# Transformer block with attention, linear recurrence and a seven-product gated feed-forward

A Trainium2 kernel in Tile, and a series of changes to it. Each change is traced through the code, then its result is given.

The last stage projects tokens in blocks 2, 3, 0, 1, normalises them, and runs the feed-forward in two pairs of blocks with a seven-product scheme for 2 by 2 block matrices. Each fp32 operand is split into a high and a low part and multiplied as three TensorE products; `hidden` loops over 22 units, with accumulator `A` in `ps0` and `B` and `C` in `ps1`. `normed_block` is a generator of eight k steps, each of which transposes four `xns` pieces into a PSUM bank and scales the bank into an SBUF tile; for block 1 that tile goes to `s_h2` by DMA. Block 1's steps and the operand splits of `build` for pair 1 are issued between the products of pair 1's first unit and just after them. Tiles take their slots at first write in code order per tag and give them back after their last reader, and the build inserts the semaphores that order the engines.

## The inputs

The reference program's inputs, by name, type and shape:

~~~text
x: float32 [1, 2048, 1024]
c: float32 [1, 1024]
ctx: float32 [1, 256, 1024]
c_ctx: float32 [1024]
w_mod: float32 [1, 1024, 6144]
b_mod: float32 [1, 6144]
g_norm1: float32 [1, 1024]
w_in: float32 [1, 1024, 3328]
g_q: float32 [1, 64]
g_k: float32 [1, 64]
lb_raw: float32 [2, 2, 512]
g_hg: float32 [1, 128]
w_out: float32 [1, 1024, 1024]
g_norm2: float32 [1, 1024]
w_gu: float32 [1, 1024, 5632]
w_down: float32 [1, 2816, 1024]
g_final: float32 [1024]
~~~

## The kernel

This version passes the check below. Parts that the changes do not touch are left out, as marked.

~~~python
from contextlib import ExitStack
import numpy as np
import concourse.bass as bass
import concourse.tile as tile
from concourse import mybir
from concourse._compat import with_exitstack
F32 = mybir.dt.float32
F32R = mybir.dt.float32r
I32 = mybir.dt.int32
AF = mybir.ActivationFunctionType
ALU = mybir.AluOpType
AX = mybir.AxisListType
P = 128
D = 1024
KT = D // P
T = 2048
NC_TOK = 256
NTOK = T + NC_TOK
DFF = 2816
NFF = DFF // P
EPS = 1e-6
NH = 4
NCH = T // P
QSCALE = 128 ** -0.5
ASCALE = 64 ** -0.5
QE = 2
NEV = 5
SP = 1
SK = 3
PUMP = 3
LAG = 2
MLAG = 4
WL = 1, 3
P5M = False
WOV = (1, 3, 5, 7)
N_NT = 4
DVE_MOD = (2, 5)
N_S, N_T, N_H = 2, 2, 2
LIVE = 2
EV_DVE = (2, 5)
QI = WOE = "gpsimd"
LEFT = ("A11", "A12", "A22", "S1", "S2", "S3", "S4")
RIGHT = ("T1", "T2", "T3", "T4")
C_Q, C_K, C_HQ, C_I, C_FF, C_FB, C_G = 0, 512, 768, 1280, 1792, 2304, 2816
def rows_bcast(ap, n=P):
    return bass.AP(tensor=ap.tensor, offset=ap.offset, ap=[[0, n], [1, ap.size()]])
def strided(base, offset, dims):
    return bass.AP(
        tensor=base.tensor,
        offset=base.offset + offset,
        ap=[list(base.ap[0])] + [list(d) for d in dims],
    )
@with_exitstack
def block_kernel(ctx: ExitStack, tc: tile.TileContext, a: dict, out: bass.AP, dbg=None):
    nc = tc.nc
    PSUM = bass.MemoryType.PSUM
    f32v = lambda t: t.bitcast(F32)
    def pool(stack, name, bufs=1, space=None, side=None):
        kw = dict(name=name, bufs=bufs, reuse_waits="tile", side=side)
        if space is not None:
            kw["space"] = space
        return stack.enter_context(tc.tile_pool(**kw))
    def dram(name, shape):
        return tc.dram_tile(list(shape), F32, name=name)
# ... lines 65 to 79 left out
    NHF = NFF // 2
# ... lines 81 to 83 left out
    identr = cst.tile([P, P], F32R, name="identr")
    ident = f32v(identr)
    with ExitStack() as st:
        ident0 = pool(st, "id0").tile([P, P], F32, name="ident0")
        nc.sync.dma_start(ident0, a["k_ident"])
        nc.vector.tensor_copy(identr, ident0)
    mhalf = cst.tile([P, 16], F32, name="mhalf")
    nc.gpsimd.memset(mhalf, -0.5)
    modc = cst.tile([P, 6, KT], F32, name="modc")
    gcol = cst.tile([P, 2, KT], F32, name="gcol")
    lbc = cst.tile([P, 2, 8], F32, name="lbc")
    def rstd_from(sp, ss, n, width, name, eng=None):
        ms = sp.tile([P, width], F32, tag="ms", name=f"ms_{name}")
        (eng or nc.vector).tensor_scalar(ms, ss, 1.0 / n, EPS, op0=ALU.mult, op1=ALU.add)
        rs = sp.tile([P, width], F32, tag="rs", name=f"rs_{name}")
        nc.gpsimd.tensor_tensor(rs, ms, mhalf[:, :width], op=ALU.pow)
        return rs
    ones = cst.tile([P, 1], F32, name="ones")
    nc.gpsimd.memset(ones, 1.0)
    sc = cst.tile([P, KT, 2], F32, name="sc")
    seg = lambda r, c0: modrow[r, c0 * D:(c0 + 1) * D].rearrange("(k p) -> k p", p=P)
    w_mod_r = a["w_mod"][0].rearrange("(p k) c -> p k c", k=KT)
    def columns(sp, ps, name, srcs, dst, tag="rw"):
        n = sum(v.shape[0] for v in srcs)
        rw = sp.tile([P, 512], F32, tag=tag, name=f"rw_{name}", **({"bufs": QE} if tag == "qe" else {}))[:32, :P]
# ... lines 109 to 112 left out
        pt = ps.tile([P, 512], F32, tag="t", name=f"pt_{name}")
        nc.tensor.transpose(pt[:, :n], rw[:n], ident[:n, :n])
        nc.vector.tensor_copy(dst, pt[:, :n])
    with ExitStack() as st:
# ... lines 117 to 120 left out
        cc = sm.tile([P, KT, 2], F32, name="cc", bufs=1)
# ... lines 122 to 124 left out
        pcol = ps_m.tile([P, 2 * KT, 2], F32, name="pcol", bufs=1)
        bcol = sm.tile([P, 2 * KT], F32, name="bcol", bufs=1)
        columns(sm, ps_t, "b", [a["b_mod"][0, :2 * D].rearrange("(k p) -> k p", p=P)], bcol)
        for j in range(8):
            wm = wmp.tile([P, KT, 256], F32, tag="wm", name=f"wm{j}")
            nc.sync.dma_start(wm, w_mod_r[:, :, j * 256:(j + 1) * 256])
            if j in DVE_MOD:
                for r in range(2):
                    acc = sm.tile([P, 256], F32, tag="acc", name=f"acc{j}{r}")
# ... lines 134 to 141 left out
            pm = ps_m.tile([P, 512], F32, tag="mm", name=f"pm{j}", bufs=2)
# ... lines 143 to 145 left out
            bm = sm.tile([2, 256], F32, tag="bm2", name=f"bm2{j}")
# ... lines 147 to 160 left out
        lr = sm.tile([P, 2, 8], F32, name="lr", bufs=1)
        columns(sm, ps_t, "lb", [a["lb_raw"][l].rearrange("d (h p) -> (d h) p", p=P) for l in range(2)],
                lr.rearrange("p a k -> p (a k)"))
        lm = sm.tile([P, 8], F32, name="lm", bufs=1)
# ... lines 165 to 172 left out
    with ExitStack() as st:
        pool(st, "rowpad", side="right").tile([P, 96], F32, name="rowpad")
# ... lines 175 to 181 left out
        for b in (4, 3, 1, 2):
            hT[b] = [hTp.tile([P, KT, sizes[b]], F32R, name=f"hT{w}{b}") for w in "hl"]
# ... lines 184 to 188 left out
        def load_w(pieces):
            i = nchunk[0]
            nchunk[0] += 1
            ws = wst_p.tile([P, KT, 256], F32, tag="wst", name=f"ws{i}")
# ... lines 193 to 198 left out
            wh = wp.tile([P, KT, 256], F32R, tag="wh", name=f"wh{i}")
            wl = wp.tile([P, KT, 256], F32R, tag="wl", name=f"wl{i}")
# ... lines 201 to 210 left out
        with ExitStack() as p1:
            ps_x = pool(p1, "ps_x", 4, PSUM)
            xh = pool(p1, "xh", 2)
            for gr in list(range(1, NTOK // 256)) + [0]:
                if gr == 0:
                    xp.close()
                    hTc = pool(st, "hTc", side="right")
                    hT[0] = [hTc.tile([P, KT, 256], F32R, name=f"hT{w}0") for w in "hl"]
# ... lines 219 to 223 left out
                for j in range(2):
                    xt = (xpp if gr else xp2).tile([P, D], F32, tag="xt", name=f"xt{gr}_{j}")
                    nc.sync.dma_start(xt, src[j * P:(j + 1) * P, :])
                    if gr:
                        jk = xp2.tile([P, D], F32, tag="jk", name=f"jk{gr}_{j}")
                    else:
                        jk = hT[0][1][:, 4 * j:4 * j + 4, :].rearrange("p k t -> p (k t)")
                    ss = sm.tile([P, 1], F32, tag="ss", name=f"ss{gr}_{j}")
# ... lines 232 to 240 left out
                for kk in range(KT // 2):
                    pt = ps_x.tile([P, 512], F32, tag="t", name=f"xT{gr}_{kk}")
# ... lines 243 to 247 left out
                    hh = xh.tile([P, 512], F32, tag="h", name=f"h{gr}_{kk}")
# ... lines 249 to 266 left out
        ghg = qp.tile([P, P], F32, name="ghg")
        nc.sync.dma_start(ghg, rows_bcast(a["g_hg"]))
        gqk = qp.tile([P, 2, 64], F32, name="gqk")
# ... lines 270 to 272 left out
        def mod_chunk(j):
            wm = wst_p.tile([P, KT, 256], F32, tag="wst", name=f"wm{j}")
            nc.sync.dma_start(wm, w_mod_r[:, :, j * 256:(j + 1) * 256])
            yield
            acc = sm.tile([P, 256], F32, tag="macc", name=f"macc{j}", bufs=1)
# ... lines 278 to 283 left out
            pm = ps_t.tile([P, 512], F32, tag="t", name=f"pm{j}")
# ... lines 285 to 291 left out
        def mm_cols(pm, w, b, c0):
            n = sizes[b]
            for k in range(KT):
                for i, (wi, hi) in enumerate(((0, 0), (0, 1), (1, 0))):
                    nc.tensor.matmul(pm[:, :n], w[wi][:, k, c0:c0 + P], hT[b][hi][:, k, :],
                                     start=(k == 0 and i == 0), stop=(k == KT - 1 and i == 2))
        def mm_rows(pm, w, b, j):
            for k in range(KT):
                for i, (wi, hi) in enumerate(((0, 0), (1, 0), (0, 1))):
                    nc.tensor.matmul(pm, hT[b][hi][:, k, j * P:(j + 1) * P], w[wi][:, k, :],
                                     start=(k == 0 and i == 0), stop=(k == KT - 1 and i == 2))
        def jobs_hq(c, w):
            for b in range(1, 5):
                for j in range(2):
                    pm = ps_mm.tile([P, 512], F32, tag="mm", name=f"hq{c}{b}{j}")
                    mm_cols(pm, w, b, j * P)
                    for u in range(2):
                        e = ev.tile([P, 256], F32, tag="ev", name=f"hqe{c}{b}{j}{u}")
# ... lines 310 to 313 left out
        def jobs_f(h, w):
            t0 = 0
            for b, n in enumerate(sizes):
                ft = evF.tile([P, 512, 2], F32, tag="ft", name=f"ft{h}{b}")
                for d in range(2):
                    pm = ps_mm.tile([P, 512], F32, tag="mm", name=f"f{h}{b}{d}")
# ... lines 320 to 328 left out
        def tiles_of(ctx_too):
            t = 0
            for b, n in enumerate(sizes):
                for j in range(n // P):
                    if b or ctx_too:
                        yield b, j, t
                    t += 1
        def jobs_i(c, w):
            for b, j, t in tiles_of(True):
                pm = ps_mm.tile([P, 512], F32, tag="mm", name=f"i{c}_{t}")
                mm_rows(pm[:, :256], w, b, j)
                e = ev.tile([P, 256], F32, tag="ev", name=f"ie{c}_{t}")
                nc.scalar.activation(e[:, :256], pm[:, :256], AF.Copy)
                nc.sync.dma_start(s_i[c][t * P:(t + 1) * P, :], e[:, :256])
                yield
        def jobs_g(c, w):
            for b, j, t in tiles_of(False):
                pm = ps_mm.tile([P, 512], F32, tag="mm", name=f"g{c}_{t}")
                mm_rows(pm[:, :256], w, b, j)
                e = ev.tile([P, 256], F32, tag="ev", name=f"ge{c}_{t}")
# ... lines 349 to 353 left out
        def jobs_q(c, w):
            for b, j, t in tiles_of(False):
                pm = ps_mm.tile([P, 512], F32, tag="mm", name=f"q{c}_{t}")
                mm_rows(pm[:, :256], w, b, j)
                e = ev.tile([P, 256], F32, tag="ev", name=f"qe{c}_{t}")
# ... lines 359 to 361 left out
        def jobs_kv(_, w):
            tiles = list(tiles_of(True))
            for b, j, t in tiles[2:] + tiles[:2]:
                pm = ps_mm.tile([P, 512], F32, tag="mm", name=f"kv_{t}")
                mm_rows(pm[:, :256], w, b, j)
                e = ev.tile([P, 256], F32, tag="ev", name=f"kve_{t}")
# ... lines 368 to 371 left out
        def qk_side(t, c):
# ... lines 373 to 377 left out
            e = qp.tile([P, 512], F32, tag="qe", name=f"e{name}", bufs=QE)
# ... lines 379 to 381 left out
            if lt is not None:
                cs = sm.tile([P, 2, 64], F32, tag="cs", name=f"cs{name}", bufs=2)
# ... lines 384 to 387 left out
            ss = sm.tile([P, 4], F32, tag="ss4", name=f"ss{name}")
# ... lines 389 to 409 left out
            if isq:
                sk = qp.tile([P, 512], F32R, tag="sk", name=f"s{name}", bufs=SK)
# ... lines 412 to 415 left out
                pt = ps_q.tile([P, 512], F32R, tag="pq", name=f"p{name}")
# ... lines 417 to 425 left out
            else:
                sf = qp.tile([P, 512], F32R, tag="sk", name=f"s{name}", bufs=SK)
# ... lines 428 to 432 left out
                pt = ps_q.tile([P, 512], F32R, tag="pq", name=f"p{name}")
# ... lines 434 to 440 left out
        def first_maxima():
            k0, kq = (w_pools[(len(steps) - 2) % 2].tile([P, KT, 256], F32R, tag=t, name=f"early{t}")
# ... lines 443 to 448 left out
            small = sm.tile([P, 256], F32, tag="macc", name="small", bufs=1)
            mn = small[:, :20].rearrange("p (h k) -> p h k", k=5)
            bank = lambda c: ps_q.tile([P, 512], F32R, tag="pq", name=f"mxfirst{c}").bitcast(F32)
# ... lines 452 to 468 left out
            pm = ps_q.tile([P, 512], F32R, tag="pq", name="pnfirst").bitcast(F32)
# ... lines 470 to 537 left out
    with ExitStack() as st:
# ... lines 539 to 553 left out
        mask = hc.tile([P, 7, P], I32, name="mask")
        class Unit:
            def __init__(self, h, u):
                self.h, self.u = h, u
                self.n = 256 if u == 0 else 512
                self.nch = self.n // P
                self.t0 = 0 if u == 0 else 256 + (u - 1) * 512
                self.lv = 0
                self.kt = [None, None]
            def load(self):
                h, u, n = self.h, self.u, self.n
                self.F = up.tile([P, 512, 2], F32, tag="F", name=f"F{h}{u}", bufs=1)
                nc.sync.dma_start(self.F[:, :n, :].rearrange("p t d -> p (t d)"),
                                  s_f[h][:, self.t0 * 2:(self.t0 + n) * 2])
                if u:
                    self.q = up.tile([P, 512], F32, tag="q", name=f"q{h}{u}", bufs=1)
                    nc.sync.dma_start(self.q, s_hq[h][:, (u - 1) * 512:u * 512])
            def prepare(self):
                h, u, n, F = self.h, self.u, self.n, self.F
                M = up.tile([P, 512], F32, tag="M", name=f"M{h}{u}_0", bufs=4)
                C = up.tile([P, 512], F32, tag="C", name=f"C{h}{u}_0", bufs=4)
# ... lines 575 to 580 left out
                if u:
                    self.A = kp.tile([P, 512], F32, tag="A", name=f"A{h}{u}", bufs=6)
                    self.Q = kp.tile([P, 2, 512], F32, tag="Q", name=f"Q{h}{u}", bufs=6)
                    self.kk = up.tile([P, 512], F32, tag="o", name=f"kk{h}{u}", bufs=2)
# ... lines 585 to 587 left out
            def diagonal(self):
                pa = ps_h.tile([P, 512], F32, tag="h", name=f"pd{self.h}{self.u}")
                for c in range(self.nch):
                    cs = slice(c * P, (c + 1) * P)
                    nc.tensor.matmul(pa[:, cs], self.kk[:, cs], self.q[:, cs], start=True, stop=True)
                nc.scalar.activation(self.A, pa, AF.Copy)
# ... lines 594 to 604 left out
            def level(self, pa=None):
# ... lines 606 to 613 left out
                M2 = up.tile([P, 512], F32, tag="M", name=f"M{h}{u}_{lv + 1}", bufs=4)
                C2 = up.tile([P, 512], F32, tag="C", name=f"C{h}{u}_{lv + 1}", bufs=4)
# ... lines 616 to 634 left out
                T2 = up.tile([P, nb // 2, 2], F32, tag=f"T{lv}", name=f"T{h}{u}_{lv}",
# ... lines 636 to 640 left out
            def keys(self, d):
                h, u = self.h, self.u
                pk = ps_h.tile([P, 512], F32, tag="h", name=f"pk{h}{u}{d}")
# ... lines 644 to 646 left out
                kt = kp.tile([P, 512], F32, tag="kb", name=f"kb{h}{u}", bufs=5) if d else \
                    up.tile([P, 512], F32, tag="kt", name=f"kt{h}{u}", bufs=3)
                nc.scalar.activation(kt[:, :self.n], pk[:, :self.n], AF.Copy)
                self.kt[d] = kt
            def forward(self, V, S):
                ps = ps_h.tile([P, 512], F32, tag="h", name=f"psf{self.h}{self.u}")
# ... lines 653 to 662 left out
            def backward(self, V):
                ps = ps_h.tile([P, 512], F32, tag="h", name=f"psb{self.h}{self.u}")
                for c in range(self.nch):
                    nc.tensor.matmul(ps[:, c * P:(c + 1) * P], self.kt[1][:, c * P:(c + 1) * P],
                                     V[:, self.t0 // P + c, :], start=True, stop=True)
                return ps.rearrange("p (c v) -> p c v", v=P)
        class Readout:
            def __init__(self, h, V, S, units, ctx):
                self.h, self.V, self.S, self.units, self.ctx = h, V, S, units, ctx
                self.states = {}
            def context(self):
                ps = self.ctx.backward(self.V)
                c = smh.tile([P, P], F32, tag="Sc", name=f"Sc{self.h}", bufs=2)
                nc.scalar.activation(c, ps[:, 0, :], AF.Copy)
                self.state(15, ps[:, 1, :], self.ctx.T[:, 0, 1:2], c)
            def state(self, g, x, coef, add):
                t = self.states[g] = smh.tile([P, P], F32, tag="Sb", name=f"Sb{self.h}_{g}", bufs=8)
                nc.vector.scalar_tensor_tensor(t, x, coef, add, op0=ALU.mult, op1=ALU.add)
            def chain(self, u):
                ps = self.units[u].backward(self.V)
                for c in range(3, -1, -1):
                    g = (u - 1) * 4 + c
                    if g:
                        self.state(g - 1, self.states[g], self.units[u].T[:, c, 1:2], ps[:, c, :])
            def output(self, u):
                h, A, Q = self.h, self.units[u].A, self.units[u].Q
                po = self.po = ps_h.tile([P, 512], F32, tag="h", name=f"po{h}{u}")
# ... lines 690 to 695 left out
                o = self.o = up.tile([P, 512], F32, tag="o", name=f"o{h}{u}", bufs=2)
                nc.scalar.activation(o, po, AF.Square)
                ss = smh.tile([P, 4], F32, tag="ss4", name=f"sso{h}{u}")
# ... lines 699 to 701 left out
                self.gt = up.tile([P, 4, P], F32, tag="gt", name=f"gt{h}{u}", bufs=1)
                nc.sync.dma_start(self.gt, s_g[h // 2][(u - 1) * 512:u * 512, (h % 2) * P:(h % 2 + 1) * P]
                                  .rearrange("(c p) v -> p c v", p=P))
            def store(self, u):
                o3 = self.o.rearrange("p (c v) -> p c v", v=P)
                nc.vector.tensor_tensor(o3, self.po.rearrange("p (c v) -> p c v", v=P),
                                        self.rs[:, :, None].to_broadcast([P, 4, P]), op=ALU.mult)
                nc.gpsimd.tensor_tensor(o3, o3, self.gt, op=ALU.mult)
                nc.sync.dma_start(s_hg[self.h][(u - 1) * 512:u * 512].rearrange("(c p) v -> p c v", p=P), o3)
        class Recurrence:
# ... lines 712 to 737 left out
            def at(self, r, j, f, *args):
                assert (r, j) not in self.plan
                self.plan[r, j] = f, args
            def values(self, h):
                self.V[h] = hp.tile([P, NTOK // P, P], F32, tag="V", name=f"V{h}", bufs=2)
                nc.sync.dma_start(self.V[h], s_i[h // 2][:, (h % 2) * P:(h % 2 + 1) * P]
                                  .rearrange("(t p) v -> p t v", p=P))
# ... lines 745 to 753 left out
            def close(self, n, d):
                self.made[n].keys(d)
            def close_context(self, h, d):
                self.ctx[h].keys(d)
            def forward_context(self, h):
                self.S[h] = hp.tile([P, NTOK // P + 1, P], F32, tag="S", name=f"S{h}")
                self.ctx[h].forward(self.V[h], self.S[h])
            def forward(self, n):
                self.made[n].forward(self.V[n // 4], self.S[n // 4])
            def readout(self, h):
                self.heads[h] = Readout(h, self.V[h], self.S[h],
                                        {u: self.made[4 * h + u - 1] for u in range(1, 5)}, self.ctx[h])
                self.heads[h].context()
            def chain(self, h, u):
                self.heads[h].chain(u)
            def output(self, h, u):
                self.heads[h].output(u)
                self.late = self.heads[h], u
# ... lines 772 to 796 left out
            def flush(self):
                if self.late is not None:
                    self.late[0].store(self.late[1])
                    self.late = None
            def round(self):
# ... lines 802 to 804 left out
                pa = ps_h.tile([P, 512], F32, tag="h", name=f"pa{live[0][1].h}{live[0][1].u}{live[0][1].lv}")
# ... lines 806 to 813 left out
        NKT = NTOK // P
        BATCH = 6
        LAGT = 3
        class Item:
            def __init__(self, n, qt, g):
                self.n, self.qt, self.g = n, qt, g
                self.nm = f"{qt}_{g}"
                self.pairs, self.sums, self.av = {}, {}, None
            def load(self):
                self.qa = qpl.tile([P, 512], F32R, tag="qa", name=f"qa{self.nm}", bufs=3)
                src = s_q[self.g][self.qt]
                for dup in range(2):
                    nc.sync.dma_start(f32v(self.qa[dup * 64:(dup + 1) * 64, :]),
                                      src[0].rearrange("d h x -> d (h x)"))
            def load_low(self):
                self.qb = QB[self.n % 2]
                nc.sync.dma_start(f32v(self.qb[:64, :]), s_q[self.g][self.qt, 1].rearrange("d h x -> d (h x)"))
            def chunk(self, c):
                if c == 0:
                    self.mn = sm.tile([P, 4, 5], F32, tag="mn", name=f"mn{self.nm}")
                s = ps_mx.tile([P, 512], F32, tag="x", name=f"mx{self.nm}_{c}")
                K = KS[self.g]
# ... lines 836 to 847 left out
                if c == 17:
                    self.neg = sm.tile([P, 4], F32, tag="neg", name=f"neg{self.nm}")
                    nc.vector.tensor_reduce(self.neg, self.mn, axis=AX.X, op=ALU.min)
            def maxima(self):
                pm = ps_h.tile([P, 512], F32, tag="h", name=f"pn{self.nm}")
                nc.tensor.transpose(pm[:4, :P], self.neg, ident)
                mr = sm.tile([4, P], F32R, tag="mr", name=f"mr{self.nm}", bufs=2)
                nc.scalar.activation(mr, pm[:4, :P], AF.Copy)
                for h in range(4):
                    nc.sync.dma_start(f32v(self.qb[64:65, h * P:(h + 1) * P]), f32v(mr[h:h + 1, :]))
            def scores(self, k):
                nm = f"{self.nm}_{k}"
                p = k // 2
                if k % 2 == 0:
                    self.pairs[p] = pp.tile([P, 1024], F32, tag="p", name=f"p{self.nm}_{p}")
                s = ps_st.tile([P, 512], F32, tag="s", name=f"s{nm}")
# ... lines 864 to 871 left out
            def add(self, p):
                t = self.sums[p // 3] = op.tile([P, 1024], F32, tag="ps", name=f"ps{self.nm}_{p}")
                nc.gpsimd.tensor_tensor(t, self.pairs[p - 1], self.pairs[p], op=ALU.add)
            def products(self, k0):
                if k0 == 0:
                    self.av = ps_av.tile([P, 512], F32, tag="av", name=f"av{self.nm}")
# ... lines 878 to 884 left out
                b = k0 // BATCH
                for n, t in enumerate((self.sums.pop(b), self.pairs[3 * b + 2])):
                    for o in range(0, 1024, 512):
                        for i in range(4):
# ... lines 889 to 891 left out
            def drain(self):
                self.ot = op.tile([P, 256], F32, tag="ot", name=f"ot{self.nm}")
                nc.scalar.activation(self.ot, self.av[:, :256], AF.Copy)
                self.li = op.tile([P, P], F32, tag="li", name=f"li{self.nm}")
                nc.vector.reciprocal(self.li, self.av[:, 256:384])
            def finish(self, ps, tag):
                pb = ps.tile([P, 512], F32, tag=tag, name=f"pb{self.nm}")
                for e in range(2):
                    nc.tensor.matmul(pb[:, e * P:(e + 1) * P], pick[:, e, :], self.li, start=True, stop=True)
                oo = op.tile([P, 256], F32, tag="oo", name=f"oo{self.nm}")
# ... lines 902 to 904 left out
        KS = [kvp.tile([P, NTOK], F32R, name=f"K{g}") for g in range(2)]
        KB = [kvp.tile([P, NTOK // 3], F32R, name=f"KB{r}") for r in range(3)]
        VS = kvp.tile([P, NKT, P], F32, name="VS")
        QB = [qpl.tile([P, 512], F32R, name=f"qb{i}") for i in range(2)]
        one32 = kvp.tile([P, 32], F32, name="one32")
        nc.gpsimd.memset(one32, 1.0)
        pick = kvp.tile([P, 2, P], F32, name="pick")
# ... lines 912 to 917 left out
        def load_kb(g, r):
            n = NTOK // 3
            nc.sync.dma_start(f32v(KB[r][:64, :]), s_k[g][:64, r * n:(r + 1) * n])
# ... lines 921 to 923 left out
        NIT = len(items)
# ... lines 925 to 929 left out
        STEPS = {0: [(0, 0)], 1: [(0, 1)], 3: [(0, 2)], 4: [(0, 3)], 6: [(0, 4)], 7: [(0, 5)],
# ... lines 931 to 943 left out
        for x in range(-6, 0):
            for n, c in chunks.pop(x):
                items[n].chunk(c)
        pending = []
        wait = 0
        outputs = {k for k, (f, _) in rec.plan.items() if f == rec.output}
        for x in range(NKT * NIT + 1):
            n, k = divmod(x, NKT)
            item = items[n] if n < NIT else None
            if item is None:
# ... lines 954 to 960 left out
                p5 = ctx.enter_context(ExitStack())
                ep = pool(p5, "ep", 3)
                wop = pool(p5, "wop")
                wo = [[wop.tile([P, D], F32R, name=f"wo{w}{k}") for w in "hl"] for k in range(KT)]
                gate1 = wop.tile([P, D], F32, name="gate1")
# ... lines 966 to 969 left out
                for k in range(KT):
                    ws = wsp.tile([P, D], F32, tag="ws", name=f"wos{k}")
# ... lines 972 to 977 left out
                def mix_token(t):
                    rw = slice(t * P, (t + 1) * P)
                    mx = mp.tile([P, D], F32, tag="mix", name=f"mix{t}")
# ... lines 981 to 985 left out
                    mh = mp.tile([P, KT, P], F32R, tag="mh", name=f"mh{t}")
                    ml = mp.tile([P, KT, P], F32R, tag="ml", name=f"ml{t}")
                    pt = ps_mt.tile([P, 512], F32, tag="t", name=f"mt{t}")
                    for i in range(4):
                        nc.tensor.transpose(pt[:, i * P:(i + 1) * P], mx[:, 512 + i * P:512 + (i + 1) * P], ident)
                    for kk, (src, eng) in enumerate(((mx[:, :512], nc.gpsimd), (pt, nc.vector))):
                        pv = src.rearrange("p (k t) -> p k t", t=P)
                        nc.scalar.activation(mh[:, kk * 4:kk * 4 + 4, :], pv, AF.Copy)
# ... lines 994 to 1012 left out
            if k == 3 and n:
                items[n - 1].drain()
            for m, c in chunks.pop(x, ()):
                items[m].chunk(c)
            if rec.late is not None:
# ... lines 1018 to 1021 left out
            for hr, j in STEPS.get(k, ()):
# ... lines 1023 to 1028 left out
                if j != 5:
                    next(rec.beside, 0)
                else:
                    made = rec.round()
# ... lines 1033 to 1037 left out
            if k % BATCH == LAGT - 1:
                made = [m for m in pending]
                pending.clear()
                for m in made:
                    next(m, 0)
                y = x - LAGT + 1 - BATCH
                if y >= 0:
                    items[y // NKT].products(y % NKT)
                for m in made:
                    next(m, 0)
    with ExitStack() as st:
        sm = pool(st, "smf", 4, side="right")
        pool(st, "padf", side="right").tile([P, 32], F32, name="padf")
        vA = pool(st, "vA", 8 * KT // 2, side="right")
        tmp = pool(st, "tmp", 10, side="right")
        ps0 = pool(st, "ps0", 4, PSUM, "right")
        t512 = lambda n: tmp.tile([P, 512], F32, tag="x", name=n)
        KH = KT // 2
        raw, V = {}, {}
        serial = [0]
        def slot(pl, dt=F32R):
            serial[0] += 1
            return pl.tile([P, 512], dt, tag="x", name=f"x{serial[0]}")
        def parts(name, src, eng, ph, pl):
            hi, lo = slot(ph), slot(pl)
            nc.scalar.activation(hi, src, AF.Copy)
            eng.tensor_tensor(lo, src, f32v(hi), op=ALU.subtract)
            v = V.setdefault(name, ([], []))
            v[0].append(hi)
            v[1].append(lo)
        def project_token(t):
            rw = slice(t * P, (t + 1) * P)
            mh, ml = mixed.pop(t)
            xn = [t512(f"xn{t}{hf}") for hf in range(2)]
            x1 = mp.tile([P, D], F32, tag="x1", name=f"x1_{t}")
            ss = sm.tile([P, 2], F32, tag="ss2", name=f"ss2_{t}")
# ... lines 1074 to 1076 left out
            for hf in range(2):
                cs = slice(hf * 512, (hf + 1) * 512)
                py = ps_y.tile([P, 512], F32, tag="y", name=f"y{t}_{hf}")
# ... lines 1080 to 1089 left out
            s1 = sm.tile([P, 1], F32, tag="ss", name=f"ss1_{t}")
# ... lines 1091 to 1095 left out
        def normed_block(blk, xns):
            tb = blk % 2
            for k in range(KT):
                pt = (ps1 if blk == 1 else ps0).tile([P, 512], F32, tag="b", name=f"nt{blk}_{k}")
                for j in range(4):
                    o = k % 4 * P
                    nc.tensor.transpose(pt[:, j * P:(j + 1) * P], xns[j][k // 4][:, o:o + P], ident)
                r, kr = divmod(k, KT // 2)
                x = slot(vA if blk >= 2 else ep if blk == 0 else spare["x"], F32)
                if blk == 1 and k % 2:
                    nc.scalar.activation(x, pt, AF.Identity, scale=modc[:, 4, k:k + 1], bias=modc[:, 5, k:k + 1])
                else:
                    nc.vector.tensor_scalar(x, pt, modc[:, 4, k:k + 1], modc[:, 5, k:k + 1],
                                            op0=ALU.mult, op1=ALU.add)
                if blk < 2:
                    nc.sync.dma_start(s_h2[blk][:, k, :], x)
                else:
                    raw[r, tb, kr] = x
                if blk == 2:
                    parts(("B11", "B21")[r], x, nc.vector if k % 2 else nc.gpsimd, vA, vA)
                if k % 2:
                    yield
        def early_sums():
            for (r, tb), (r0, tb0), (r1, tb1) in (((0, 0), (0, 1), (0, 0)), ((0, 1), (1, 1), (0, 1))):
                for k in range(KH):
                    nc.vector.tensor_tensor(raw[r, tb, k], raw[r0, tb0, k], raw[r1, tb1, k], op=ALU.subtract)
                yield
        spare = {}
        before = iter(())
        early = iter(())
        for blk in (2, 3, 0, 1):
            xns = []
            for j in range(4):
                xns.append(project_token(blk * 4 + j))
                if j < 2:
                    next(before, 0)
                    next(before, 0)
                else:
                    next(early, 0)
            before = normed_block(blk, xns)
            if blk == 3:
                early = early_sums()
        p5.close()
        wraw = pool(st, "wraw", 2, side="right")
        vB = pool(st, "vB", 6 * KH, side="right")
        ps1 = pool(st, "ps1", 4, PSUM, "right")
        bank = lambda n, p: p.tile([P, 512], F32, tag="b", name=n)
        def build(pair):
            def diff(x, y):
                t = t512(f"d{serial[0]}_{len(V)}")
                nc.vector.tensor_tensor(t, x, y, op=ALU.subtract)
                return t
            if pair == 0:
                V.clear()
                for tb in range(2):
                    for k in range(KT):
                        x = raw[k // KH, tb, k % KH] = slot(vA, F32)
                        nc.sync.dma_start(x, s_h2[tb][:, k, :])
                    yield
                for r, n in enumerate(("B11", "B21")):
                    for k in range(KH):
                        parts(n, raw[r, 0, k], nc.vector, vA, vA)
                    yield
                for _ in early_sums():
                    yield
            T1 = [raw.pop((0, 0, k)) for k in range(KH)]
            for t in T1:
                parts("T1", t, nc.vector, vB, vB)
            yield
            T2 = T1
            for k, t in enumerate(T1):
                nc.vector.tensor_tensor(t, raw[1, 1, k], t, op=ALU.subtract)
            for t in T2:
                parts("T2", t, nc.vector, vB, vB)
            yield
            for k in range(KH):
                parts("B22", raw.pop((1, 1, k)), nc.vector, vB, vB)
            yield
            T4 = [diff(raw.pop((1, 0, k)), T2.pop(0)) for k in range(KH)]
            for k in range(KH):
                parts("T3", raw.pop((0, 1, k)), nc.vector, vA, vA)
            yield
            for t in T4:
                parts("T4", t, nc.vector, vA, vA)
# ... lines 1180 to 1182 left out
        def fetch(pair, ff):
            gu = fetched[pair, ff] = [wraw.tile([P, KT, P], F32, tag=f"w{ab}", name=f"w{pair}_{ff}{ab}")
                                      for ab in range(2)]
            for ab, w in enumerate(gu):
                c0 = ab * DFF + ff * P
                nc.sync.dma_start(w, a["w_gu"][0, :, c0:c0 + P].rearrange("(k p) c -> p k c", p=P))
        SPE = mybir.EngineType.SP
        loads = ExitStack()
        def fixed_loads(on):
            if on:
                loads.enter_context(tc.manual_schedule(engines={SPE}))
            else:
                loads.close()
        def hidden(pair, side, made, tail):
            with ExitStack() as d1:
                wva = pool(d1, "wva", 8)
                wsum = pool(d1, "wsum", 4)
                wvb = pool(d1, "wvb", 12)
                if pair:
                    spare["x"] = pool(d1, "hx", 4)
                def weights(ff):
                    nm = f"{pair}_{ff}"
                    g, u = fetched.pop((pair, ff))
                    H = KT // 2
                    a11, a12, a21, a22 = g[:, :H], g[:, H:], u[:, :H], u[:, H:]
                    out = {}
                    def parts(n, src, eng):
                        hi, lo = ((wva if n in ("A11", "A12") else wvb).tile([P, H, P], F32R, tag="v", name=f"{n}{x}{nm}")
                                  for x in "hl")
                        nc.scalar.activation(hi, src, AF.Copy)
                        eng.tensor_tensor(lo, src, f32v(hi), op=ALU.subtract)
                        out[n] = hi, lo
                    def total(n, x, y, op):
                        t = wsum.tile([P, H, P], F32, tag="s", name=f"{n}{nm}")
                        nc.gpsimd.tensor_tensor(t, x, y, op=op)
                        return t
                    parts("A11", a11, nc.vector)
                    parts("A12", a12, nc.vector)
                    yield out
                    s1 = total("S1", a21, a22, ALU.add)
                    parts("S1", s1, nc.gpsimd)
                    s2 = total("S2", s1, a11, ALU.subtract)
                    parts("S2", s2, nc.vector)
                    s4 = total("S4", a12, s2, ALU.subtract)
                    parts("S4", s4, nc.vector)
                    s3 = total("S3", a11, a21, ALU.subtract)
                    parts("S3", s3, nc.gpsimd)
                    parts("A22", a22, nc.gpsimd)
                    yield out
                def product(acc, w, x, start, stop):
                    for k in range(KH):
                        for i, (wi, xi) in enumerate(((0, 0), (0, 1), (1, 0))):
                            nc.tensor.matmul(acc, w[wi][:, k, :], x[xi][k],
                                             start=(start and k == 0 and i == 0),
                                             stop=(stop and k == KH - 1 and i == 2),
                                             skip_group_check=True)
                def first(ff):
                    if (pair, ff) not in fetched:
                        fetch(pair, ff)
                    ws = weights(ff)
                    W = next(ws)
                    A = bank(f"pA{pair}_{ff}", ps0)
                    product(A, W["A11"], V["B11"], True, False)
                    r0 = t512(f"r0{pair}_{ff}")
                    nc.scalar.activation(r0, A, AF.Copy)
                    return ws, W, A, r0
                def store(n, j, t):
                    nc.sync.dma_start(s_hid[pair][n][j], t)
# ... lines 1251 to 1258 left out
                for n, ff in enumerate(order):
# ... lines 1260 to 1262 left out
                    B, C = (bank(f"p{b}{nm}", ps1) for b in "BC")
                    if n:
                        next(ws)
                    if n == 2 and not pair:
                        fixed_loads(False)
# ... lines 1268 to 1274 left out
                    if n == 0:
                        next(ws)
                        next(made, 0)
                    product(B, W["S1"], V["T1"], True, False)
                    r4 = t512(f"r4{nm}")
                    nc.scalar.activation(r4, B, AF.Copy)
                    next(made, 0)
                    product(A, W["S2"], V["T2"], False, False)
                    next(before, 0)
                    r1 = t512(f"r1{nm}")
                    nc.scalar.activation(r1, A, AF.Copy)
                    next(made, 0)
                    product(B, W["S4"], V["B22"], False, True)
                    next(before, 0)
                    nc.vector.tensor_tensor(r1, B, r1, op=ALU.add)
                    nc.scalar.activation(r1, r1, AF.Silu)
                    next(made, 0)
                    product(A, W["S3"], V["T3"], False, False)
                    next(before, 0)
                    nc.vector.tensor_tensor(r4, A, r4, op=ALU.add)
                    nc.gpsimd.tensor_tensor(r1, r1, r4, op=ALU.mult)
                    next(made, 0)
                    if n + 1 < NFF:
                        nxt = first(order[n + 1])
                    product(A, W["A22"], V["T4"], False, True)
                    nc.vector.tensor_tensor(r0, A, r0, op=ALU.mult)
                    if n == 0:
                        for _ in before:
                            pass
                        border.close()
                    h[half] = r0, r1
                    store(("A11", "A12")[half], j, r0)
                    if half:
                        store("A22", j, r1)
                        (a11, a21), (a12, a22) = h[0], h[1]
                        s3, s2, s4 = (t512(f"s{i}{nm}") for i in "324")
                        nc.gpsimd.tensor_tensor(s3, a11, a21, op=ALU.subtract)
                        store("S3", j, s3)
# ... lines 1313 to 1318 left out
                        h = {}
                        next(side, 0)
        quadrant = lambda r, c, j: a["w_down"][0, (r * NHF + j) * P:(r * NHF + j + 1) * P, c * 512:(c + 1) * 512]
        def right_sums():
            for j in range(NHF):
                b = {}
                for r in range(2):
                    for c in range(2):
                        t = b[r, c] = tmp.tile([P, 512], F32, tag="x", name=f"wq{j}{r}{c}")
                        nc.sync.dma_start(t, quadrant(r, c, j))
                nc.vector.tensor_tensor(b[0, 0], b[0, 1], b[0, 0], op=ALU.subtract)
                nc.sync.dma_start(s_wt["T1"][j], b[0, 0])
                nc.vector.tensor_tensor(b[0, 1], b[1, 1], b[0, 1], op=ALU.subtract)
                nc.sync.dma_start(s_wt["T3"][j], b[0, 1])
                nc.vector.tensor_tensor(b[1, 1], b[1, 1], b[0, 0], op=ALU.subtract)
                nc.sync.dma_start(s_wt["T2"][j], b[1, 1])
                nc.vector.tensor_tensor(b[1, 0], b[1, 0], b[1, 1], op=ALU.subtract)
                nc.sync.dma_start(s_wt["T4"][j], b[1, 0])
                yield
        AHEAD = 4
        direct = {"B11": (0, 0), "B21": (1, 0), "B22": (1, 1)}
        plan = [("A11", "B11", "A", True, False, (0, 0)), ("S1", "T1", "B", True, False, (1, 1)),
                ("S2", "T2", "A", False, False, (0, 1)), ("S4", "B22", "B", False, True, (0, 1)),
                ("S3", "T3", "A", False, False, (1, 1)), ("A12", "B21", "C", True, True, (0, 0)),
                ("A22", "T4", "A", False, True, (1, 0))]
        steps = [(n, j) for n in range(len(plan)) for j in range(NHF)]
        raws = {}
        def load(pair, i):
# ... lines 1347 to 1350 left out
            t = raws[pair, i] = wraw.tile([P, D], F32, tag=f"w{i % 2}", name=f"lr{pair}_{i}")
            nc.sync.dma_start(t[:, :512], s_hid[pair][ln][j])
            nc.sync.dma_start(t[:, 512:], quadrant(*direct[rn], j) if rn in direct else s_wt[rn][j])
        def down(pair, side, tail):
            with ExitStack() as d2:
# ... lines 1356 to 1360 left out
                gate2 = rowp.tile([P, D], F32, name=f"gate2{pair}")
                gfin = rowp.tile([P, D], F32, name=f"gfin{pair}")
                ready = {}
                def exact(i):
                    if i >= len(steps):
                        return
                    t = raws.pop((pair, i))
                    ready[i] = []
                    for f in range(2):
                        src = t[:, f * 512:(f + 1) * 512]
                        hi, lo = (slot(vA) if pair == 0 else
                                  (dwa, dwb)[i % 2].tile([P, 512], F32R, tag="p", name=f"{x}{pair}_{i}{f}")
# ... lines 1373 to 1378 left out
                def rows(tb, t):
                    y = ys[tb, t] = (y0p, y1p)[tb].tile([P, D], F32, tag="y", name=f"y{pair}{tb}{t}")
                    nc.sync.dma_start(y, s_x1[row(tb, t), :])
                def square(tb, cb, t):
                    cs = slice(cb * 512, (cb + 1) * 512)
                    if (tb, t) not in sss:
                        sss[tb, t] = sm.tile([P, 2], F32, tag="ssd", name=f"ssf{pair}{tb}{t}", bufs=8)
                    x = t512(f"sq{pair}{tb}{cb}{t}")
                    nc.scalar.activation(x, ys[tb, t][:, cs], AF.Square, accum_out=sss[tb, t][:, cb:cb + 1])
                def norm(tb, t):
                    s1 = sm.tile([P, 1], F32, tag="ss", name=f"ss1f{pair}{tb}{t}")
                    nc.vector.tensor_tensor(s1, sss[tb, t][:, 0:1], sss[tb, t][:, 1:2], op=ALU.add)
                    return rstd_from(sm, s1, D, 1, f"xf{pair}{tb}{t}")
                def emptied(n, acc, t):
# ... lines 1393 to 1395 left out
                    y = ys[tb, t]
                    x = t512(f"yg{pair}{n}{t}")
                    nc.vector.tensor_tensor(x, acc, gate2[:, cs], op=ALU.mult)
                    (nc.vector if last else nc.gpsimd).tensor_tensor(y[:, cs], y[:, cs], x, op=ALU.add)
# ... lines 1400 to 1415 left out
                def mms(i, t):
                    n, j = steps[i]
                    start, stop = plan[n][3:5]
                    (lh, ll), (rh, rl) = ready[i]
                    for f, (l, r) in enumerate(((lh, rh), (lh, rl), (ll, rh))):
                        nc.tensor.matmul(cur[t], l[:, t * P:(t + 1) * P], r, start=(start and j == 0 and f == 0),
                                         stop=(stop and j == NHF - 1 and f == 2), skip_group_check=True)
# ... lines 1423 to 1429 left out
                for i, (n, j) in enumerate(steps):
                    bk, start = plan[n][2:4]
                    if j == 0 and start:
                        banks[bk] = [bank(f"pd{pair}{bk}{t}", ps0 if bk == "A" else ps1) for t in range(4)]
                    cur = banks[bk]
                    exact(i + 1)
# ... lines 1436 to 1451 left out
                    if pending:
                        emptied(*pending.pop(0))
                    if j == NHF - 1 and n < len(plan) - 1:
                        pending += [(n, cur[t], t) for t in range(4)]
                    if i >= 4 and i % 6 == 0:
                        next(side, 0)
                for t in range(4):
                    for i in range(len(steps) - kept, len(steps)):
                        mms(i, t)
                    emptied(len(plan) - 1, cur[t], t)
        def loads_down(pair):
            for i in range(AHEAD):
                load(pair, i)
        def loads_hidden():
            for ff in order[:2]:
                fetch(0, ff)
# ... lines 1468 to 1470 left out
        for _ in todo:
            pass
        hidden(0, iter(()), iter(()), lambda: None)
        down(0, iter(()), lambda: None)
def _constants():
    inv = np.float32(10000.0) ** (-np.arange(0, 32, 2, dtype=np.float32) / np.float32(32))
    row = np.repeat(np.arange(T // 64, dtype=np.float32), 64)
    col = np.tile(np.arange(64, dtype=np.float32), T // 64)
# ... lines 1479 to 1488 left out
_INS = ["x", "c", "ctx", "c_ctx", "w_mod", "b_mod", "g_norm1", "w_in", "g_q", "g_k", "lb_raw",
        "g_hg", "w_out", "g_norm2", "w_gu", "w_down", "g_final"]
_OUTS = [((1, T, D), "float32")]
def kernel(**inputs):
# ... lines 1493 to 1498 left out
    for name, arr in given.items():
        arrays[f"in_{name}_dram"] = arr
        args[name] = nc.dram_tensor(f"in_{name}_dram", arr.shape, mybir.dt.from_np(arr.dtype),
                                    kind="ExternalInput").ap()
    outs = [nc.dram_tensor(f"out_{i}_dram", s, mybir.dt.from_np(np.dtype(d)), kind="ExternalOutput").ap()
# ... lines 1504 to 1509 left out
~~~

## The check

Each version is built for the chip and then run in the instruction-level simulator with its race detector on. The run must end, and the outputs must be finite and agree with the reference within bounds. A version can fail by a data race (a PSUM bank conflict among them), a semaphore race, a deadlock, NaN or inf, wrong values, a read of memory that it has not written, or a refusal by the build. The simulator fills memory that was never written with NaN and refuses most reads of bytes that still belong to an earlier tile. Tile gives a tile its slot at its first write; tiles of one tag take their slots in the order in which the code first writes them, while other ready work may be reordered; a deadlock over slots is found when the kernel is built.

## Change 1, to the kernel above

~~~diff
--- before.py
+++ after.py
@@ -1096,12 +1096,12 @@
         def normed_block(blk, xns):
             tb = blk % 2
             for k in range(KT):
-                pt = (ps1 if blk == 1 else ps0).tile([P, 512], F32, tag="b", name=f"nt{blk}_{k}")
+                pt = ps0.tile([P, 512], F32, tag="b", name=f"nt{blk}_{k}")
                 for j in range(4):
                     o = k % 4 * P
                     nc.tensor.transpose(pt[:, j * P:(j + 1) * P], xns[j][k // 4][:, o:o + P], ident)
                 r, kr = divmod(k, KT // 2)
-                x = slot(vA if blk >= 2 else ep if blk == 0 else spare["x"], F32)
+                x = slot(vA if blk >= 2 else ep if blk == 0 else vB, F32)
                 if blk == 1 and k % 2:
                     nc.scalar.activation(x, pt, AF.Identity, scale=modc[:, 4, k:k + 1], bias=modc[:, 5, k:k + 1])
                 else:
~~~

Block 1's transposes in `normed_block` take their banks from `ps0` instead of `ps1`, and its scaled tiles come from `vB` instead of `spare["x"]`. Two things are to be checked: whether `vB` can give each of block 1's tiles a slot beside the live parts of `T1`, `T2` and `B22`, and whether `ps0` can serve the transposes while `A` is still accumulating.

`vB` has `6 * KH` = 24 slots. At `n == 0` the steps of `made` write 8 parts of `T1` and 8 of `T2`. The call after the `S2` product then writes the tiles of k = 0 and 1, and the next step of `made` writes 8 parts of `B22`. The two tiles return after their DMA to `s_h2`, so `B22` brings the pool to 24, and k = 2's tile is next in order. `product(B, W["S1"], V["T1"], True, False)` and the `S2` and `S4` products read all 24 in each of 22 units, so no slot returns before the last unit.

`ps0` has 4 banks. `A` holds one; k = 2, 3 and 4 fill three that cannot be read out, because every later scaled tile queues behind k = 2's. k = 5 waits. Even with `A`'s bank returned, k = 5 takes it, and the next unit's `bank(f"pA{pair}_{ff}", ps0)` meets four stuck banks. That unit needs a bank, the bank needs a `vB` slot, and the slot needs the last unit: a deadlock.

Verdict: it deadlocks.

Result: the version deadlocked.

~~~text
DeadlockException: Deadlock detected!
Tile w1_130_22423 (needed by I-22425, InstDMACopy from kernel.py::1188) is waiting for a slot of tag 'w0' of pool 'wraw' (bufs=2); all of that tag's slots are held by w1_120_22113, w1_20_22254.
Tile x67_21707 (needed by I-21708, InstTensorScalarPtr from kernel.py::1108) is waiting for a slot of tag 'x' of pool 'vB' (bufs=24); all of that tag's slots are held by x41_21594, x42_21595, x43_21598, x44_21599, x45_21602, x46_21603, x47_21606, x48_21607, x49_21628, x50_21629, x51_21632, x52_21633, x53_21636, x54_21637, x55_21640, x56_21641, x59_21674, x60_21675, x61_21678, x62_21679, x63_21682, x64_21683, x65_21686, x66_21687.
[cut]
~~~

## Change 2, to the kernel above

~~~diff
--- before.py
+++ after.py
@@ -1101,7 +1101,7 @@
                     o = k % 4 * P
                     nc.tensor.transpose(pt[:, j * P:(j + 1) * P], xns[j][k // 4][:, o:o + P], ident)
                 r, kr = divmod(k, KT // 2)
-                x = slot(vA if blk >= 2 else ep if blk == 0 else spare["x"], F32)
+                x = slot(vA if blk >= 2 else ep, F32) if blk != 1 else t512(f"hb{k}")
                 if blk == 1 and k % 2:
                     nc.scalar.activation(x, pt, AF.Identity, scale=modc[:, 4, k:k + 1], bias=modc[:, 5, k:k + 1])
                 else:
@@ -1160,7 +1160,7 @@
                     yield
             T1 = [raw.pop((0, 0, k)) for k in range(KH)]
             for t in T1:
-                parts("T1", t, nc.vector, vB, vB)
+                parts("T1", t, nc.gpsimd if pair else nc.vector, vB, vB)
             yield
             T2 = T1
             for k, t in enumerate(T1):
@@ -1169,14 +1169,14 @@
                 parts("T2", t, nc.vector, vB, vB)
             yield
             for k in range(KH):
-                parts("B22", raw.pop((1, 1, k)), nc.vector, vB, vB)
+                parts("B22", raw.pop((1, 1, k)), nc.gpsimd if pair else nc.vector, vB, vB)
             yield
             T4 = [diff(raw.pop((1, 0, k)), T2.pop(0)) for k in range(KH)]
             for k in range(KH):
                 parts("T3", raw.pop((0, 1, k)), nc.vector, vA, vA)
             yield
             for t in T4:
-                parts("T4", t, nc.vector, vA, vA)
+                parts("T4", t, nc.gpsimd if pair else nc.vector, vA, vA)
             yield
         order = [j + half * NHF for j in range(NHF) for half in range(2)]
         fetched = {}
~~~

Block 1's scaled tiles come from `tmp` through `t512` instead of `spare["x"]`, and the low parts of `T1`, `B22` and `T4` are computed on GpSimd when `pair` is 1. Two things are to be checked: whether `tmp` has slots for the `hb` tiles beside `xns`, `r0` and `r4`, and whether the in-place subtraction making `T2` waits for GpSimd's reads of `T1`.

`tmp` has 10 slots. `xns` holds two halves of four tokens, 8 tiles; `r0` is the ninth and `r4` the tenth. The `next(before, 0)` after the `S2` product asks for `hb0`, which stands before `r1` and the `T4` differences in the tag's order. By `xns[j][k // 4]`, a half-0 tile is read by k = 0 to 3 and returns only after k = 3. In `ps1`, `B` keeps one of 4 banks until `nc.vector.tensor_tensor(r1, B, r1, op=ALU.add)`, and `r1` is behind `hb0`. k = 0, 1 and 2 take the other three and cannot be read out without `hb0`, so k = 3 has no bank. `r4` waits for its multiply with `r1`, and `r0` for the product with `T4`; both are behind `hb0` too. With 10 of 10 slots and 4 of 4 banks held, the circle is closed.

`T2 = T1` names the same tiles, which GpSimd reads in `parts` and VectorE overwrites. The build tracks that read and makes the subtraction wait, so this place holds; the first one deadlocks.

Verdict: it deadlocks.

Result: the version deadlocked.

~~~text
DeadlockException: Deadlock detected!
Tile w1_121_22114 (needed by I-22116, InstDMACopy from kernel.py::1188) is waiting for a slot of tag 'w1' of pool 'wraw' (bufs=2); all of that tag's slots are held by w1_111_21547, w1_11_21945.
Tile hb0_21661 (needed by I-21662, InstTensorScalarPtr from kernel.py::1108) is waiting for a slot of tag 'x' of pool 'tmp' (bufs=10); all of that tag's slots are held by r01_0_21544, r41_0_21622, xn40_21088, xn41_21089, xn50_21209, xn51_21210, xn60_21330, xn61_21331, xn70_21419, xn71_21420.
Tile nt1_3_21710 (needed by I-21711, InstMatmult from kernel.py::1102) is waiting for a slot of tag 'b' of pool 'ps1' (bufs=4); all of that tag's slots are held by nt1_0_21656, nt1_1_21664, nt1_2_21702, pB1_0_21550.
[cut]
~~~

## Change 3, to the kernel above

~~~diff
--- before.py
+++ after.py
@@ -1160,7 +1160,7 @@
                     yield
             T1 = [raw.pop((0, 0, k)) for k in range(KH)]
             for t in T1:
-                parts("T1", t, nc.vector, vB, vB)
+                parts("T1", t, nc.gpsimd if pair else nc.vector, vB, vB)
             yield
             T2 = T1
             for k, t in enumerate(T1):
@@ -1169,14 +1169,14 @@
                 parts("T2", t, nc.vector, vB, vB)
             yield
             for k in range(KH):
-                parts("B22", raw.pop((1, 1, k)), nc.vector, vB, vB)
+                parts("B22", raw.pop((1, 1, k)), nc.gpsimd if pair else nc.vector, vB, vB)
             yield
             T4 = [diff(raw.pop((1, 0, k)), T2.pop(0)) for k in range(KH)]
             for k in range(KH):
                 parts("T3", raw.pop((0, 1, k)), nc.vector, vA, vA)
             yield
             for t in T4:
-                parts("T4", t, nc.vector, vA, vA)
+                parts("T4", t, nc.gpsimd if pair else nc.vector, vA, vA)
             yield
         order = [j + half * NHF for j in range(NHF) for half in range(2)]
         fetched = {}
@@ -1273,6 +1273,8 @@
                     nc.vector.tensor_tensor(r0, C, r0, op=ALU.add)
                     nc.scalar.activation(r0, r0, AF.Silu)
                     if n == 0:
+                        for _ in before:
+                            pass
                         next(ws)
                         next(made, 0)
                     product(B, W["S1"], V["T1"], True, False)
@@ -1280,7 +1282,6 @@
                     nc.scalar.activation(r4, B, AF.Copy)
                     next(made, 0)
                     product(A, W["S2"], V["T2"], False, False)
-                    next(before, 0)
                     r1 = t512(f"r1{nm}")
                     nc.scalar.activation(r1, A, AF.Copy)
                     next(made, 0)
~~~

Pair 1's low parts of `T1`, `B22` and `T4` move to GpSimd, and `before` is drained ahead of the first `S1` product, with one later `next(before, 0)` removed. Two things are to be checked: whether `ps1` and `hx` can turn over for the whole drain before `B` is first written, and whether the in-place subtraction making `T2` waits for GpSimd's reads of `T1`.

`normed_block(1, xns)` first runs here, after `ps1` and `hx` are opened. Each of its 8 steps takes one bank, reads it into one `hx` tile on VectorE or ScalarE, and sends that tile to `s_h2`; no step needs a `tmp` or `vB` slot. `C` holds at most one of 4 banks, until `nc.vector.tensor_tensor(r0, C, r0, op=ALU.add)`, so at least three banks and four `hx` slots turn over freely. `B` is first written after k = 7 and takes a returned bank. The 8 `xns` tiles lose their last reader on the way, and `r0`, `r4`, `r1` and four `T4` differences need 7 of `tmp`'s 10 slots.

`parts("T1", t, nc.gpsimd if pair else nc.vector, vB, vB)` reads `t` on GpSimd, and `nc.vector.tensor_tensor(t, raw[1, 1, k], t, op=ALU.subtract)` overwrites it on VectorE. The build tracks the readers of each tile and gives the subtraction a wait on GpSimd's read. All operands moved to GpSimd lie in SBUF, which it can reach. The remaining `next(before, 0)` calls find an exhausted generator and return 0.

Verdict: it passes the check.

Result: the version passed the check.

## Change 4, on top of change 3

~~~diff
--- before.py
+++ after.py
@@ -1096,12 +1096,12 @@
         def normed_block(blk, xns):
             tb = blk % 2
             for k in range(KT):
-                pt = (ps1 if blk == 1 else ps0).tile([P, 512], F32, tag="b", name=f"nt{blk}_{k}")
+                pt = ps0.tile([P, 512], F32, tag="b", name=f"nt{blk}_{k}")
                 for j in range(4):
                     o = k % 4 * P
                     nc.tensor.transpose(pt[:, j * P:(j + 1) * P], xns[j][k // 4][:, o:o + P], ident)
                 r, kr = divmod(k, KT // 2)
-                x = slot(vA if blk >= 2 else ep if blk == 0 else spare["x"], F32)
+                x = slot(vA if blk >= 2 else ep, F32) if blk != 1 else t512(f"hb{k}")
                 if blk == 1 and k % 2:
                     nc.scalar.activation(x, pt, AF.Identity, scale=modc[:, 4, k:k + 1], bias=modc[:, 5, k:k + 1])
                 else:
@@ -1120,7 +1120,6 @@
                 for k in range(KH):
                     nc.vector.tensor_tensor(raw[r, tb, k], raw[r0, tb0, k], raw[r1, tb1, k], op=ALU.subtract)
                 yield
-        spare = {}
         before = iter(())
         early = iter(())
         for blk in (2, 3, 0, 1):
@@ -1198,8 +1197,6 @@
                 wva = pool(d1, "wva", 8)
                 wsum = pool(d1, "wsum", 4)
                 wvb = pool(d1, "wvb", 12)
-                if pair:
-                    spare["x"] = pool(d1, "hx", 4)
                 def weights(ff):
                     nm = f"{pair}_{ff}"
                     g, u = fetched.pop((pair, ff))
@@ -1273,8 +1270,6 @@
                     nc.vector.tensor_tensor(r0, C, r0, op=ALU.add)
                     nc.scalar.activation(r0, r0, AF.Silu)
                     if n == 0:
-                        for _ in before:
-                            pass
                         next(ws)
                         next(made, 0)
                     product(B, W["S1"], V["T1"], True, False)
@@ -1282,6 +1277,7 @@
                     nc.scalar.activation(r4, B, AF.Copy)
                     next(made, 0)
                     product(A, W["S2"], V["T2"], False, False)
+                    next(before, 0)
                     r1 = t512(f"r1{nm}")
                     nc.scalar.activation(r1, A, AF.Copy)
                     next(made, 0)
~~~

Block 1's transposes move to `ps0` and its scaled tiles to `tmp`, the `hx` pool goes, and the early drain of `before` becomes a `next(before, 0)` after the `S2` product. Two things are to be checked: whether `ps0` can serve the transposes beside the accumulating `A`, and whether `tmp` has slots for the `hb` tiles beside `xns`, `r0` and `r4`.

`ps0` has 4 banks. `A` keeps one from the unit's first product until `product(A, W["A22"], V["T4"], False, True)` and the multiply after it. The transposes of k = 0, 1 and 2 take the other three, and k = 3 needs one of them back. A bank returns when its scaled tile is written, and that tile is now an `hb` tile in `tmp`.

`tmp` has 10 slots: 8 `xns` tiles, `r0` and `r4`. `hb0` is the eleventh, and in the tag's order it precedes `r1` and the `T4` differences. The half-0 `xns` tiles are read by k = 0 to 3, so none returns before k = 3 has been transposed. `r4` returns after `nc.gpsimd.tensor_tensor(r1, r1, r4, op=ALU.mult)`, which needs `r1`. `r0` waits for the `T4` product, and so does `A`'s bank; both `r1` and `T4` queue behind `hb0`. So `hb0` waits for an `xns` slot, the slot for k = 3, k = 3 for a bank, and the bank for `hb0`. All 10 slots and all 4 banks are held, and the build deadlocks.

Verdict: it deadlocks.

Result: the version deadlocked.

~~~text
DeadlockException: Deadlock detected!
Tile hb0_21658 (needed by I-21659, InstTensorScalarPtr from kernel.py::1108) is waiting for a slot of tag 'x' of pool 'tmp' (bufs=10); all of that tag's slots are held by r01_0_21541, r41_0_21619, xn40_21088, xn41_21089, xn50_21209, xn51_21210, xn60_21330, xn61_21331, xn70_21419, xn71_21420.
Tile nt1_3_21707 (needed by I-21708, InstMatmult from kernel.py::1102) is waiting for a slot of tag 'b' of pool 'ps0' (bufs=4); all of that tag's slots are held by nt1_0_21653, nt1_1_21661, nt1_2_21699, pA1_0_21528.
[cut]
~~~

## Change 5, on top of change 3

~~~diff
--- before.py
+++ after.py
@@ -1101,7 +1101,7 @@
                     o = k % 4 * P
                     nc.tensor.transpose(pt[:, j * P:(j + 1) * P], xns[j][k // 4][:, o:o + P], ident)
                 r, kr = divmod(k, KT // 2)
-                x = slot(vA if blk >= 2 else ep if blk == 0 else spare["x"], F32)
+                x = slot(vA if blk >= 2 else ep if blk == 0 else vB, F32)
                 if blk == 1 and k % 2:
                     nc.scalar.activation(x, pt, AF.Identity, scale=modc[:, 4, k:k + 1], bias=modc[:, 5, k:k + 1])
                 else:
@@ -1273,8 +1273,6 @@
                     nc.vector.tensor_tensor(r0, C, r0, op=ALU.add)
                     nc.scalar.activation(r0, r0, AF.Silu)
                     if n == 0:
-                        for _ in before:
-                            pass
                         next(ws)
                         next(made, 0)
                     product(B, W["S1"], V["T1"], True, False)
@@ -1282,6 +1280,7 @@
                     nc.scalar.activation(r4, B, AF.Copy)
                     next(made, 0)
                     product(A, W["S2"], V["T2"], False, False)
+                    next(before, 0)
                     r1 = t512(f"r1{nm}")
                     nc.scalar.activation(r1, A, AF.Copy)
                     next(made, 0)
~~~

Block 1's scaled tiles come from `vB` instead of `spare["x"]`, and the early drain of `before` is replaced by a `next(before, 0)` after the `S2` product. Two things are to be checked: whether `vB` can give these tiles slots beside the live parts of `T1`, `T2` and `B22`, and whether the transposes' banks in `ps1` are released in time for later `B` and `C`.

`vB` has 24 slots. The steps of `made` in the first unit write 8 parts of `T1`, 8 of `T2` and, after the `next(before, 0)` that follows the `S2` product, 8 of `B22`. That call writes only the tiles of k = 0 and 1, which return after their DMA. `B22` then fills the pool, and k = 2's tile is next in the tag's order. The `S1`, `S2` and `S4` products of all 22 units read these 24 parts, so k = 2 gets no slot before the last unit.

`ps1` has 4 banks. The first unit can still finish, since `B` leaves its bank at `nc.vector.tensor_tensor(r1, B, r1, op=ALU.add)`. k = 2, 3, 4 and 5 then occupy all four, and none can be read out, because every later scaled tile queues behind k = 2's. k = 6 waits for a bank. The loop before `border.close()` issues k = 6 and 7 ahead of the second unit's `B` and `C`, which therefore get no bank. The units wait for `ps1`, `ps1` for `vB`, and `vB` for the last unit: a deadlock.

Verdict: it deadlocks.

Result: the version deadlocked.

~~~text
DeadlockException: Deadlock detected!
Tile x67_21707 (needed by I-21708, InstTensorScalarPtr from kernel.py::1108) is waiting for a slot of tag 'x' of pool 'vB' (bufs=24); all of that tag's slots are held by x41_21594, x42_21595, x43_21598, x44_21599, x45_21602, x46_21603, x47_21606, x48_21607, x49_21628, x50_21629, x51_21632, x52_21633, x53_21636, x54_21637, x55_21640, x56_21641, x59_21674, x60_21675, x61_21678, x62_21679, x63_21682, x64_21683, x65_21686, x66_21687.
Tile w1_130_22423 (needed by I-22425, InstDMACopy from kernel.py::1188) is waiting for a slot of tag 'w0' of pool 'wraw' (bufs=2); all of that tag's slots are held by w1_120_22113, w1_20_22254.
[cut]
~~~

## Change 6, on top of change 3

~~~diff
--- before.py
+++ after.py
@@ -1273,8 +1273,6 @@
                     nc.vector.tensor_tensor(r0, C, r0, op=ALU.add)
                     nc.scalar.activation(r0, r0, AF.Silu)
                     if n == 0:
-                        for _ in before:
-                            pass
                         next(ws)
                         next(made, 0)
                     product(B, W["S1"], V["T1"], True, False)
@@ -1282,6 +1280,7 @@
                     nc.scalar.activation(r4, B, AF.Copy)
                     next(made, 0)
                     product(A, W["S2"], V["T2"], False, False)
+                    next(before, 0)
                     r1 = t512(f"r1{nm}")
                     nc.scalar.activation(r1, A, AF.Copy)
                     next(made, 0)
~~~

The drain of `before` ahead of the first `S1` product is removed, and a `next(before, 0)` is put back after the `S2` product. Two things are to be checked: whether `tmp`'s ten slots can supply `r0`, `r4`, `r1` and the `T4` differences while `xns` tiles are still held, and whether `ps1` and `hx` can serve block 1's steps between the products into `B`.

At `n == 0` the 8 `xns` tiles, `r0` and `r4` fill `tmp`'s 10 slots, and `r1` waits. The half-0 `xns` tiles are read by k = 0 to 3. The restored call issues k = 0 and 1, and the call after the `S4` product issues k = 2 and 3. Neither these transposes nor the `B22` parts and the `S4` product ahead of them read `r1`, so they are ready work that can pass its copy. After k = 3 four slots return, for `r1` and three `T4` differences. The `S3` product needs `T3`, not the fourth difference; then `nc.gpsimd.tensor_tensor(r1, r1, r4, op=ALU.mult)` is the last reader of `r4`, whose slot can serve the fourth difference.

In `ps1`, `C` is given back at `nc.vector.tensor_tensor(r0, C, r0, op=ALU.add)` and `B` holds one bank, so three serve the transposes. k = 3 takes a bank that an earlier step returns. Each of the four `hx` slots is read only by a DMA to `s_h2` and returns without `r1` or `T4`. k = 6 and 7 follow before `border.close()`, ahead of the next `B` and `C`.

Verdict: it passes the check.

Result: the version passed the check.

## Change 7, on top of change 6

~~~diff
--- before.py
+++ after.py
@@ -1096,12 +1096,12 @@
         def normed_block(blk, xns):
             tb = blk % 2
             for k in range(KT):
-                pt = (ps1 if blk == 1 else ps0).tile([P, 512], F32, tag="b", name=f"nt{blk}_{k}")
+                pt = ps0.tile([P, 512], F32, tag="b", name=f"nt{blk}_{k}")
                 for j in range(4):
                     o = k % 4 * P
                     nc.tensor.transpose(pt[:, j * P:(j + 1) * P], xns[j][k // 4][:, o:o + P], ident)
                 r, kr = divmod(k, KT // 2)
-                x = slot(vA if blk >= 2 else ep if blk == 0 else spare["x"], F32)
+                x = slot(vA if blk >= 2 else ep if blk == 0 else vB, F32)
                 if blk == 1 and k % 2:
                     nc.scalar.activation(x, pt, AF.Identity, scale=modc[:, 4, k:k + 1], bias=modc[:, 5, k:k + 1])
                 else:
@@ -1198,8 +1198,6 @@
                 wva = pool(d1, "wva", 8)
                 wsum = pool(d1, "wsum", 4)
                 wvb = pool(d1, "wvb", 12)
-                if pair:
-                    spare["x"] = pool(d1, "hx", 4)
                 def weights(ff):
                     nm = f"{pair}_{ff}"
                     g, u = fetched.pop((pair, ff))
~~~

Block 1's transposes move from `ps1` to `ps0`, its scaled tiles come from `vB`, and the `hx` pool is no longer opened. Two things are to be checked: whether `ps0` can serve the transposes beside `A` and the next unit's accumulator, and whether `vB` can give block 1's tiles slots beside the parts of `T1`, `T2` and `B22` that later products read.

The order of first writes in `ps0`, with its 4 banks, is `A` of the first unit, k = 0 to 5, and then the accumulator that `nxt = first(order[n + 1])` opens. A transpose bank returns only when its scaled tile is written, and that now takes a slot of `vB`.

`vB` has `6 * KH` = 24 slots. `T1` and `T2` take 16. The tiles of k = 0 and 1 pass through and return after their DMA to `s_h2`. The next step of `made` writes the 8 parts of `B22`, and the pool is full. k = 2's tile comes next. `product(B, W["S4"], V["B22"], False, True)` and the `S1` and `S2` products read the 24 parts in every one of 22 units, so none returns before the last.

So k = 2, 3 and 4 hold three banks for good, beside `A`, and k = 5 waits. If `A` returns its bank, k = 5 occupies it and the next accumulator finds none. Later units wait for a bank, the banks for `vB`, and `vB` for the last unit. The circle is closed and the build deadlocks.

Verdict: it deadlocks.

Result: the version deadlocked.

~~~text
DeadlockException: Deadlock detected!
Tile x67_21704 (needed by I-21705, InstTensorScalarPtr from kernel.py::1108) is waiting for a slot of tag 'x' of pool 'vB' (bufs=24); all of that tag's slots are held by x41_21591, x42_21592, x43_21595, x44_21596, x45_21599, x46_21600, x47_21603, x48_21604, x49_21625, x50_21626, x51_21629, x52_21630, x53_21633, x54_21634, x55_21637, x56_21638, x59_21671, x60_21672, x61_21675, x62_21676, x63_21679, x64_21680, x65_21683, x66_21684.
Tile w1_21_22252 (needed by I-22254, InstDMACopy from kernel.py::1188) is waiting for a slot of tag 'w1' of pool 'wraw' (bufs=2); all of that tag's slots are held by w1_11_21942, w1_121_22111.
[cut]
~~~
